# A change to a kernel

A Trainium2 kernel in raw Bass. Each change is traced through the code before it is run; then its result is given, and at the end why.

## The inputs

From the reference program:

~~~python
D_MODEL = 1024
BATCH = 1
SEQ = 256
DEPTH = 2
GRID_W = 64
CTX_LEN = 256
HEAD_DIM = 64
N_HEADS_A = 8
N_KV_A = 2
N_HEADS_B = 8
N_KV_B = 2
N_HEADS_N = 8
BRANCH_WIDTH = 8 * HEAD_DIM
N_BRANCHES = 3
Q_BLOCK = 128
WINDOW = 128
NA_ROWS = 8
NA_COLS = 16
ROPE_THETA = 10000.0
N_EXPERTS = 16
N_GROUPS = 4
EXPERTS_PER_GROUP = N_EXPERTS // N_GROUPS
TOP_K = 2
D_FF_EXPERT = 512
EPS = 1e-6
NEG_INF = -1e30
ATTN_SCALE = HEAD_DIM ** -0.5
IN_SPLITS = (N_HEADS_A * HEAD_DIM, N_KV_A * HEAD_DIM, N_KV_A * HEAD_DIM,
             N_HEADS_B * HEAD_DIM, N_KV_B * HEAD_DIM, N_KV_B * HEAD_DIM,
             N_HEADS_N * HEAD_DIM, N_HEADS_N * HEAD_DIM, N_HEADS_N * HEAD_DIM,
             N_BRANCHES * D_MODEL)
IN_COLS = sum(IN_SPLITS)
IN_OFFSETS = tuple(int(o) for o in np.cumsum(IN_SPLITS)[:-1])
kernel_name = 'hybrid_dit_parallel_attn_moe'
_drawn_inputs = setup_inputs
def setup_inputs(seed: int = 0) -> dict:
    key = jax.random.key(seed)
    ks = jax.random.split(key, 24)
    def nrm(k, shape, s):
        return jax.random.normal(k, shape, jnp.float32) * s
    return {
        'x': nrm(ks[0], (BATCH, SEQ, D_MODEL), 1.0),
        'c': nrm(ks[1], (BATCH, D_MODEL), 1.0),
        'ctx': nrm(ks[2], (BATCH, CTX_LEN, D_MODEL), 1.0),
        'c_ctx': nrm(ks[3], (D_MODEL,), 1.0),
        'w_mod': nrm(ks[4], (DEPTH, D_MODEL, 6 * D_MODEL), 0.5 * D_MODEL ** -0.5),
        'b_mod': nrm(ks[5], (DEPTH, 6 * D_MODEL), 0.02),
        'norm1': 1.0 + nrm(ks[6], (DEPTH, D_MODEL), 0.1),
        'norm2': 1.0 + nrm(ks[7], (DEPTH, D_MODEL), 0.1),
        'w_in': nrm(ks[8], (DEPTH, D_MODEL, IN_COLS), D_MODEL ** -0.5),
        'q_norm_a': 1.0 + nrm(ks[9], (DEPTH, HEAD_DIM), 0.1),
        'k_norm_a': 1.0 + nrm(ks[10], (DEPTH, HEAD_DIM), 0.1),
        'sink_b': nrm(ks[11], (DEPTH, N_HEADS_B), 1.0),
        'rpb_n': nrm(ks[12], (DEPTH, N_HEADS_N, 2 * NA_ROWS - 1, 2 * NA_COLS - 1), 0.5),
        'w_branch': nrm(ks[13], (DEPTH, N_BRANCHES, BRANCH_WIDTH, D_MODEL), BRANCH_WIDTH ** -0.5),
        'w_out': nrm(ks[14], (DEPTH, D_MODEL, D_MODEL), D_MODEL ** -0.5),
        'w_router': nrm(ks[15], (D_MODEL, N_EXPERTS), D_MODEL ** -0.5),
        'router_bias': nrm(ks[16], (N_EXPERTS,), 0.01),
        'w_e_gate': nrm(ks[17], (DEPTH, N_EXPERTS, D_MODEL, D_FF_EXPERT), D_MODEL ** -0.5),
        'w_e_up': nrm(ks[18], (DEPTH, N_EXPERTS, D_MODEL, D_FF_EXPERT), D_MODEL ** -0.5),
        'w_e_down': nrm(ks[19], (DEPTH, N_EXPERTS, D_FF_EXPERT, D_MODEL), D_FF_EXPERT ** -0.5),
        'final_norm': 1.0 + nrm(ks[20], (D_MODEL,), 0.1),
    }
def setup_inputs(seed=0):
    import zlib
    import numpy as np
    out = dict(_drawn_inputs(seed))
    spreads = {}
    factors = {'q_norm_a': 5.666, 'k_norm_a': 3.109, 'sink_b': 8.0}
    for name, (base, spread) in spreads.items():
        noise = np.random.default_rng([zlib.crc32(name.encode()), seed]).standard_normal(out[name].shape)
        drawn = base * np.exp(spread * noise) if base else spread * noise
        out[name] = jnp.asarray(drawn.astype(out[name].dtype))
    for name, factor in factors.items():
        out[name] = (out[name] * factor).astype(out[name].dtype)
    return out
~~~

## The kernel

This version passes the check below. Parts that the changes do not touch are left out, as marked.

~~~python
from contextlib import ExitStack
import concourse.bass as bass
from concourse import mybir
F32 = mybir.dt.float32
F16 = mybir.dt.float16
BF16 = mybir.dt.bfloat16
I32 = mybir.dt.int32
ALU = mybir.AluOpType
ACT = mybir.ActivationFunctionType
AX = mybir.AxisListType.X
P = 128
D = 1024
KD = D // P
L = 2
SEQ, CTX = 256, 256
NT = (SEQ + CTX) // P
NLAT = SEQ // P
DH = 64
# ... lines 19 to 23 left out
NE = 16
# ... lines 25 to 43 left out
A, B, N = range(NB)
# ... lines 45 to 49 left out
T_ROPES = T_ROPEC + NLAT * DH
T_IOTA = T_ROPES + NLAT * DH
T_RANK = T_IOTA + P
T_EBASE = T_RANK + NE
T_EPS = T_EBASE + NE
T_COLS = T_EPS + 1
# ... lines 56 to 65 left out
    nq = len(queries(l))
# ... lines 67 to 108 left out
def unit_uses(l):
# ... lines 110 to 113 left out
    i, nq = 0, len(queries(l))
    for n in range(NB):
        uses.append(((f"wb{n}", l), 1000 + i + 2 * nq - 1))
        for half in range(2):
            uses.append(((f"g{n}{half}", l), 1000 + i + nq - 1))
            for t in queries(l):
                uses += [(("mod", lm, j), 1000 + end) for lm, j, first, end in late_mods(l) if first == i]
# ... lines 121 to 123 left out
def plan_units():
    sections, landed, held, place = [], {}, {}, []
    total, last, done = [0] * SLOTS, [None] * SLOTS, [-SLOTS] * SLOTS
    for l in range(L):
        order, late = [], set()
        for key, end in unit_uses(l):
            slot = min(range(SLOTS), key=lambda s: (done[s], s))
            order.append((key, slot, last[slot], last[slot] in late))
            total[slot] += 16 * (2 if key[0] in ("kvab", "wb0", "wb1") else 1)
            landed[key] = (slot, total[slot])
            last[slot], done[slot] = key, end
            if end >= 1000:
                late.add(key)
        sections.append(order)
        freed = sorted(range(SLOTS), key=lambda s: (done[s], s))
# ... lines 139 to 144 left out
def build(nc, t_in, out):
# ... lines 146 to 151 left out
    with ExitStack() as es:
        def sb(name, shape, dt=F32):
            return es.enter_context(nc.sbuf_tensor(name + "_sb", shape, dt))
        def sem(name):
            return es.enter_context(nc.semaphore(name))
        ring = sb("ring", [P, SLOTS, KD, CW])
        X = sb("X", [P, NT, D])
        HT = sb("HT", [P, KD, NT * P])
        QR = sb("QR", [P, NB * 4 * NT * P])
        KR = sb("KR", [P, 6 * D])
        MB = sb("MB", [P, 4 * D + 8])
        WK = sb("WK", [P, 2 * D])
        tab = sb("tab", [P, T_COLS])
# ... lines 165 to 172 left out
        rstd = sb("rstd", [P, NT])
# ... lines 174 to 186 left out
        selh = sb("selh", [P, NT, NE], F16)
# ... lines 188 to 197 left out
        bank = [es.enter_context(nc.psum_tensor(f"bank{i}", [P, CW], F32)) for i in range(8)]
        ident = tab[:, T_IDENT:T_IDENT + P]
        WR = [ring[:, s] for s in range(SLOTS)]
        spare = [[W.rearrange("p (k n) -> p k n", k=KD // 2) for W in pair] for pair in (
            (X[:, NLAT:NT].rearrange("p a b -> p (a b)"), WK[:, :]),
# ... lines 203 to 211 left out
        modb = MB[:, 0:4 * D].rearrange("p (s a n) -> p s a n", s=2, a=2)
# ... lines 213 to 216 left out
        r_num, r_base, r_light, r_move, r_row, r_rank = (MB[:, 1024 + NE * i:1040 + NE * i] for i in range(6))
        r_fix = MB[:, 1120:1120 + 2 * NE].rearrange("p (i e) -> p i e", i=2)
        r_more = MB[:, 1280:1280 + NE * NE].rearrange("p (a b) -> p a b", a=NE)
        pick01 = MB[:, 2 * D:2 * D + 2 * NT * P].rearrange("p (e t j) -> p e t j", e=2, t=NT)
        r_pick = MB[:, 1792:1792 + 2 * NT].rearrange("p (t e) -> p t e", t=NT)
# ... lines 222 to 252 left out
        h2n = [QR[:, D * t:D * t + D] for t in range(NT)]
# ... lines 254 to 267 left out
        ygat = [[W[:, at + D * k:at + D * k + D] for k in range(2)]
                for W, at in ((HTf, 2 * D), (QR, 2 * D), (QR, 0), (KR, 2 * D))]
        add_bank = [(bank[i], bank[i + 1]) for i in (0, 2, 2, 6)]
        w_in_slot = [sem(f"w_in_slot{s}") for s in range(SLOTS)]
        w_in_spare = [sem(f"w_in_spare{j}") for j in range(2)]
        tab_in = sem("tab_in")
        const_in = sem("const_in")
        x_in = sem("x_in")
        ctx_in_x = sem("ctx_in_x")
        c_in = sem("c_in")
        late_in = [[sem(f"late_in{l}_{i}") for i in range(2)] for l in range(L)]
        acc_ready = sem("acc_ready")
        acc_used = sem("acc_used")
        gq_in = sem("gq_in")
        vec_in = sem("vec_in")
        vec_tr = sem("vec_tr")
        vec_ready = sem("vec_ready")
        raw_row = sem("raw_row")
        row_tr = sem("row_tr")
        mod_col = sem("mod_col")
        h_mod = sem("h_mod")
        cT_ready = sem("cT_ready")
        mod_mm = sem("mod_mm")
        mod_row = sem("mod_row")
        mod_store = [sem(f"mod_store{i}") for i in range(4)]
        modb_in = sem("modb_in")
        gout_in = sem("gout_in")
        sq_done = sem("sq_done")
# ... lines 296 to 301 stand in the diff
        proj_mm = sem("proj_mm")
        hsq_done = sem("hsq_done")
        hms_done = sem("hms_done")
        hrt_done = sem("hrt_done")
        v_used = sem("v_used")
        nat_ready = sem("nat_ready")
        nat_tr = sem("nat_tr")
        nat_copied = sem("nat_copied")
        qk_mm = sem("qk_mm")
        bias_in = [sem(f"bias_in{i}") for i in range(NBIAS)]
        bias_ready = sem("bias_ready")
        nm_ready = sem("nm_ready")
        exp_done = sem("exp_done")
        p_norm = sem("p_norm")
        pt_tr = sem("pt_tr")
        pt_copied = sem("pt_copied")
        pv_mm = sem("pv_mm")
        o_copied = sem("o_copied")
        gate_mm = sem("gate_mm")
        branch_mm = sem("branch_mm")
        sig_ready = sem("sig_ready")
        merged = sem("merged")
        y_tr = sem("y_tr")
        y_copied = sem("y_copied")
        out_mm = sem("out_mm")
        x_att = sem("x_att")
        col2_in = sem("col2_in")
        col2_tr = sem("col2_tr")
# ... lines 330 to 337 left out
        sel_ready = sem("sel_ready")
        pos_mm = sem("pos_mm")
# ... lines 340 to 342 left out
        pick_ready = sem("pick_ready")
# ... lines 344 to 368 left out
        def releases(key):
            if key[0] == "mod":
                _, l, j = key
# ... lines 372 to 374 left out
                return acc_ready, before(half_mods, phase) + 1 + next(
                    end for *block, first, end in late_mods(phase) if block == [l, j])
            if key[0] == "expert":
                _, l, s = key
# ... lines 379 to 381 left out
            name, l = key
# ... lines 383 to 396 left out
        def _(eng):
            def source(key):
                if key[0] == "mod":
                    return [(slice(0, CW), t_in["w_mod"][key[1], :, CW * key[2]:CW * key[2] + CW])]
                name, l = key
# ... lines 402 to 410 left out
            def load(key, slot, prev):
                if prev is not None:
                    eng.wait_ge(*releases(prev))
                if key[0] in ("wb0", "wb1"):
                    src = t_in["w_branch"][key[1], int(key[0][2])].rearrange("(g j d) n -> g d j n", g=2, d=DH)
# ... lines 416 to 418 left out
                if key[0] == "wb2":
                    src = t_in["w_branch"][key[1], N].rearrange("(k p) n -> p k n", p=P)
                    eng.dma_start(wdown[slot], src).then_inc(w_in_slot[slot], 16)
                    return
                for cols, src in source(key):
                    src = src.rearrange("(p k) n -> p k n" if key[0] == "mod" else "(k p) n -> p k n", p=P)
# ... lines 425 to 455 left out
            def load_biases(l):
                pairs = att_pairs(l)
                first = before(att_pairs, l) + pairs.index((N, 0, 0))
                eng.wait_ge(nat_copied, NAT[l])
                for n in range(NLAT * H):
                    if n >= NBIAS:
                        eng.wait_ge(nm_ready, 2 * first + n - NBIAS + 1)
                    load_bias(l, n)
            for l in range(L):
                biased_yet = False
                for i, (key, slot, prev, late) in enumerate(sections[l]):
# ... lines 467 to 471 left out
                    if key == ("qa", 1):
                        for t in range(NT):
                            eng.wait_ge(ygat_in[t], 32)
                    load(key, slot, prev)
# ... lines 476 to 508 left out
        def _(eng):
            dma = eng.dma_start
            def load_bmod(l, dst, first, done):
                n = dst.shape[-1]
                dma(dst, t_in["b_mod"][l, CW * first:CW * first + n].unsqueeze(0).broadcast_to([2, n])).then_inc(done, 16)
            def load_norm(l, done):
                dma(norm_row, t_in["norm2"][l].unsqueeze(0).broadcast_to([2, D])).then_inc(done, 16)
# ... lines 516 to 521 left out
            def load_modb(l, first):
                for s in range(2):
                    for a, part in ((0, first + 1), (1, first)):
                        dma(modb[:, s, a], mod_d[l, s, part * D:(part + 1) * D].unsqueeze(0).broadcast_to([P, D]))\
# ... lines 526 to 534 left out
            dma(sink[:, :, :], t_in["sink_b"].unsqueeze(0).broadcast_to([P, L, H])).then_inc(const_in, 16)
            dma(rbias[:, :], t_in["router_bias"].unsqueeze(0).broadcast_to([P, NE])).then_inc(const_in, 16)
            dma(wr[:, :, :], t_in["w_router"].rearrange("(k p) e -> p k e", p=P)).then_inc(const_in, 16)
            def load_gout(l, part):
                for s in range(2):
                    dma(gout[:, s], mod_d[l, s, part * D:(part + 1) * D].unsqueeze(0).broadcast_to([P, D]))\
                        .then_inc(gout_in, 16)
            for l in range(L):
                nq = len(queries(l))
                M0, M = before(att_pairs, l), len(att_pairs(l))
                for i, name in enumerate(("q_norm_a", "k_norm_a")):
                    dma(gq[:, i], t_in[name][l].unsqueeze(0).broadcast_to([P, DH])).then_inc(gq_in, 16)
                if l == 0:
                    eng.wait_ge(const_in, 80)
                eng.wait_ge(nat_copied, NAT[l])
                some = t_in["x"][:, 0:HALF].broadcast_to([first_row(l, NE) // HALF, HALF, D])
                dma(hs_d[l][0:first_row(l, NE)].rearrange("(c p) d -> c p d", p=HALF), some).then_inc(rows_set, 16)
                dma(y_d[l][first_row(l, NE - 1):first_row(l, NE)], t_in["x"][0, 0:HALF]).then_inc(rows_set, 16)
                for n in range(NLAT * H):
                    i = n % NBIAS
                    eng.wait_ge(bias_in[i], 32 * ((l * NLAT * H + n) // NBIAS + 1))
                    rows = bias[i].rearrange("c (i k) -> c i k", i=4)
                    window = masks[:, M_COLWIN:M_COLWIN + GRID_W].unsqueeze(1).broadcast_to([P, 4, GRID_W])
                    eng.tensor_tensor(rows, rows, window, ALU.add).then_inc(bias_ready, 1)
                eng.wait_ge(pv_mm, M0 + M)
                load_bmod(l, MB[0:2, D:4 * D], FIRST, late_in[l][0])
                load_norm(l, late_in[l][0])
                G0 = before(merge_jobs, l)
                eng.wait_ge(branch_mm, G0 + 2 * nq)
                load_bmod(l, QR[0:2, 0:D], NMOD - 2, late_in[l][1])
                for j in range(FIRST, NMOD):
                    store_mod(l, j)
                    if j == FIRST + 5:
                        for i in range(2, 6):
                            last = stored(l, FIRST + i)
                            eng.wait_ge(mod_store[last % 4], 16 * (last // 4 + 1))
                        for strm in range(2):
                            dma(col2_rows[2 * KD * strm:2 * KD * (strm + 1)],
                                mod_d[l, strm, 3 * D:5 * D].rearrange("(r p) -> r p", p=P)).then_inc(col2_in, 16)
                mod_stored(l)
                load_gout(l, 2)
# ... lines 576 to 581 stand in the diff
                load_gout(l, 5)
                for i in range(2):
                    eng.wait_ge(h2_store[i], 8 * (NT * l + nq))
                eng.wait_ge(rows_set, 32 * (l + 1))
                eng.wait_ge(slot_ready, l + 1)
                for t in range(nq):
                    for k in range(2):
                        eng.indirect_dma_start(hs_d[l], bass.IndirectOffsetOnAxis(ap=slot_i[:, k, t:t + 1], axis=0),
                                               h2n[t], None).then_inc(rows_put, 16)
                eng.wait_ge(rows_put, 32 * (NT * l + nq))
                def load_rows(q):
                    n = NE * l + q
                    rows = CAP if full_rows(l, q) else HALF
                    if q >= 2:
                        eng.wait_ge(hg_tr, n if q == 2 else n - 1)
                    dma(hg[q % 2][0:rows], hs_d[l][first_row(l, q):first_row(l, q) + rows]).then_inc(hg_in[q % 2], 16)
                load_rows(2)
                for q in range(NE - 1):
                    if q + 3 < NE:
                        load_rows(q + 3)
                    if l and q == 2:
                        eng.wait_ge(put_ready, 2)
                        dma(modb[:, 0, 0], t_in["final_norm"].unsqueeze(0).broadcast_to([P, D])).then_inc(const_in, 16)
                    n = NE * l + q
                    eng.wait_ge(yd_lo, n + 1)
                    eng.wait_ge(yd_hi, fulls(n + 1))
                    if full_rows(l, q):
# ... lines 609 to 644 left out
            for t in range(NLAT):
                eng.wait_ge(hn_ready, NT * 3 + NLAT + t + 1)
# ... lines 647 to 649 left out
        def _(eng):
# ... lines 651 to 653 left out
            eng.dma_start(tab[:, :], t_in["tab"]).then_inc(tab_in, 16)
            for t in range(NLAT):
                eng.dma_start(X[:, t], x[0, P * t:P * t + P]).then_inc(x_in, 16)
# ... lines 657 to 660 left out
            def norm_root(t, squares):
                nonlocal n_norm
                act(squares[t], X[:, t], ACT.Square, accum_out=ssq[:, t:t + 1]).then_inc(sq_done, 1)
                n_norm += 1
                eng.wait_ge(sq_done, n_norm)
                act(rms[:, t:t + 1], ssq[:, t:t + 1], ACT.Sqrt, bias=tab[:, T_EPS:T_EPS + 1], scale=1.0 / D)\
# ... lines 667 to 684 left out
            for l in range(L):
                nq = len(queries(l))
                if l == 0:
                    eng.wait_ge(tab_in, 16)
                    for s in range(2):
                        if s:
# ... lines 691 to 694 left out
                            for t in range(NLAT):
                                eng.dma_start(X[:, NLAT + t], ctx_in[0, P * t:P * t + P]).then_inc(ctx_in_x, 16)
# ... lines 697 to 712 left out
                def copy_nat(u, t):
                    nonlocal n_nat
# ... lines 715 to 865 left out
                act(hrt[:, 0:1], tab[:, T_EPS:T_EPS + 1], ACT.Sqrt)
# ... lines 867 to 870 left out
        def _(eng):
            tt, ts, stt = eng.tensor_tensor, eng.tensor_scalar, eng.scalar_tensor_tensor
            steps = [0]
            def link(ins):
                ins.then_inc(dve_step, 1)
                steps[0] += 1
                eng.wait_ge(dve_step, steps[0])
            def finish_row(j, row):
                part, half = divmod(j, 2)
                if part == 4:
                    link(row)
                    stt(mod_out(0, j), mod_out(0, j), 1.0, norm_row[:, CW * half:CW * half + CW], ALU.add, ALU.mult)\
# ... lines 883 to 888 left out
            def columns_of(l, j, sums):
# ... lines 890 to 894 left out
                b = vec[:, at:at + KD // 2].unsqueeze(1).broadcast_to(both)
                made = tt(dst, sums[:, 0:KD].rearrange("p (c s) -> p s c", s=2), b, ALU.add)
                if part:
                    link(made)
                    at = KD * l + KD // 2 * half
                    gain = vec[:, at:at + KD // 2].unsqueeze(1).broadcast_to(both)
                    made = stt(dst, dst, 1.0, gain, ALU.add, ALU.mult)
                made.then_inc(mod_col, 1)
            def modulated_in_place(strm, ks):
                eng.wait_ge(h_copied, 2 * NLAT * (strm + 1))
                for k in ks:
                    h = HT[:, k, NLAT * P * strm:NLAT * P * (strm + 1)]
                    ts(h, h, modc[:, 0, 1, strm, k:k + 1], modc[:, 0, 0, strm, k:k + 1], ALU.mult, ALU.add)\
                        .then_inc(h_mod, 1)
            def half_mod(l, i):
# ... lines 910 to 916 left out
                link(ts(a, WR[slot][:, 0], cT[:, 0, strm:strm + 1], None, ALU.mult))
                for k in range(1, KD - 1):
                    link(stt(a, WR[slot][:, k], cT[:, k, strm:strm + 1], a, ALU.mult, ALU.add))
                stt(a, WR[slot][:, KD - 1], cT[:, KD - 1, strm:strm + 1], a, ALU.mult, ALU.add).then_inc(acc_ready, 1)
            def late_rows(l, m):
                lm, j, first, end = late_mods(l)[m]
                if m == 0:
                    eng.wait_ge(late_in[l][0], 32)
                if j == NMOD - 2:
                    eng.wait_ge(late_in[l][1], 16)
                pair = (before(half_mods, l) + end) // 2
                eng.wait_ge(acc_used, pair + 1)
                if j < FIRST:
                    eng.wait_ge(mod_row, FIRST)
                    raw(lm, j, bank[6 + pair % 2])
                    return
                if j >= FIRST + 2:
                    last_use = stored(lm, j - 2)
                    eng.wait_ge(mod_store[last_use % 4], 16 * (last_use // 4 + 1))
                sums = [bank[6 + pair % 2][HALF * side:HALF * side + 2, :] for side in range(2)]
                row = mod_out(lm, j)
                if first < end:
                    link(tt(row, sums[1], bias_row(lm, j), ALU.add))
                    finish_row(j, tt(row, row, sums[0], ALU.add))
                else:
                    finish_row(j, tt(row, sums[end % 2], bias_row(lm, j), ALU.add))
            n_hn = 0
            n_norm = 0
            def inverse_root(t):
                nonlocal n_norm
# ... lines 947 to 959 stand in the diff
                if l or t >= 2:
                    eng.wait_ge(h_tr, NT * l + t - 1 if t >= 2 else NT)
                ts(hn[t % 2], X[:, t], rstd[:, t:t + 1], None, ALU.mult).then_inc(hn_ready, 1)
                n_hn += 1
            n_hsq, n_nat = 0, 0
            eng.wait_ge(vec_tr, 1)
            eng.tensor_copy(vec[:, :], bank[4][:, 0:VEC]).then_inc(vec_ready, 1)
            eng.wait_ge(vec_ready, 1)
            for i, j in enumerate(FIRST_ORDER):
                eng.wait_ge(mod_mm, 2 * (i + 1))
                raw(0, j, bank[j])
                if i == 0:
                    for t in range(NLAT):
                        scaled(0, t)
                else:
                    columns_of(0, FIRST_ORDER[i - 1], bank[FIRST_ORDER[i - 1]])
                if i == 2:
                    eng.wait_ge(mod_col, 2)
                    modulated_in_place(0, range(KD // 2))
            columns_of(0, FIRST_ORDER[-1], bank[FIRST_ORDER[-1]])
            eng.wait_ge(mod_col, FIRST)
            modulated_in_place(0, range(KD // 2, KD))
            for t in range(NLAT, NT):
                scaled(0, t)
            modulated_in_place(1, range(KD))
            for l in range(L):
                nq = len(queries(l))
# ... lines 987 to 989 left out
                def normed(pb, k, gain, scale_in_root):
                    nonlocal n_hsq
                    eng.wait_ge(hsq_done, n_hsq + 1)
                    link(eng.tensor_reduce(hss[:, 0:k], heads(hsq[:, 0:k * DH], k), AX, ALU.add))
                    if scale_in_root:
                        ts(hss[:, 0:k], hss[:, 0:k], DH * EPS, None, ALU.add).then_inc(hms_done, 1)
                    else:
                        ts(hss[:, 0:k], hss[:, 0:k], 1.0 / DH, EPS, ALU.mult, ALU.add).then_inc(hms_done, 1)
# ... lines 998 to 1001 left out
                    link(tt(o, heads(pb, k), hrs[:, 0:k].unsqueeze(2).broadcast_to([P, k, DH]), ALU.mult))
                    return o, gq[:, gain].unsqueeze(1).broadcast_to([P, k, DH])
                def rotate(v, k, t, dst, view):
                    r1, r2 = rope1[:, 0:k * DH], rope2[:, 0:k * DH]
                    cos = tab[:, T_ROPEC + DH * t:T_ROPEC + DH * t + DH].unsqueeze(1).broadcast_to([P, k, DH])
# ... lines 1007 to 1009 left out
                    for xx in range(2):
                        c0 = T_ROPES + DH * t + 32 * xx
                        sin = tab[:, c0:c0 + 32].rearrange("p (a i) -> p a i", a=2).unsqueeze(1)\
                            .broadcast_to([P, k, 2, 16])
# ... lines 1014 to 1022 left out
                for j, (u, t) in enumerate(proj_jobs(l)):
# ... lines 1024 to 1049 left out
                    elif u == "qb":
                        if t < NLAT:
                            link(ts(hn_a, pb[:, :], DH ** -0.5, None, ALU.mult))
                            last = rotate(hn_a, H, t, dst, pair_view)
                        else:
                            last = ts(pair_view(dst, False), pair_view(pb[:, :], True), DH ** -0.5, None, ALU.mult)
                    elif u == "qn":
                        last = ts(dst, pb[:, :], DH ** -0.5, None, ALU.mult)
# ... lines 1058 to 1067 left out
                for s in range(M + 2):
                    d = s - 2
                    if 0 <= d < M:
# ... lines 1071 to 1076 left out
                        for side in range(2):
                            ts(probs[i + side][:, w], probs[i + side][:, w], rcp[:, i + side:i + side + 1], None,
                               ALU.mult).then_inc(p_norm, 1)
                    if s < M:
                        b, t, j = pairs[s]
                        p = M0 + s
                        first = 0 if t < NLAT else SEQ
                        if s >= 3 and biased(b, t):
                            eng.wait_ge(pt_tr, 2 * p - 4)
                        for side in range(2):
# ... lines 1087 to 1090 left out
                            if not biased(b, t):
                                eng.tensor_reduce(nm, bk[:, first:CW], AX, ALU.max, negate=True).then_inc(nm_ready, 1)
                                continue
                            dst, m1, m2 = probs[i], mx[:, i:i + 1], mx2[:, i:i + 1]
                            if b == B:
                                eng.tensor_copy(dst[:, CW:CW + 1], sink[:, l, h:h + 1])
                                k, add, start = slice(first, CW), M_BAND + CW * (t % NLAT), sink[:, l, h:h + 1]
                                add = masks[:, add + first:add + CW]
# ... lines 1099 to 1107 left out
                            ts(nm, m1, -1.0, None, ALU.mult).then_inc(nm_ready, 1)
# ... lines 1109 to 1133 left out
                        link(tt(sg[i % 2], sg[i % 2], bank[2 + i % 2][:, :], ALU.mult))
                        tt(y, y, sg[i % 2], ALU.add).then_inc(merged, 1)
                for pair in range(len(merge_jobs(l)) // 2 - 1, halves // 2):
                    for m in ends[pair]:
                        late_rows(l, m)
                eng.wait_ge(merged, before(merge_jobs, l) + len(merge_jobs(l)))
                eng.wait_ge(col2_tr, l + 1)
                link(eng.tensor_copy(col2.rearrange("p s a k -> p (s a k)"), bank[3][:, 0:4 * KD]))
                for strm in range(2):
                    wide = [P, KD, NE]
                    shift, scale = (col2[:, strm, a].unsqueeze(2).broadcast_to(wide) for a in range(2))
                    made = xT0[:, strm, 0:KD * NE].rearrange("p (k e) -> p k e", k=KD)
                    tt(wrg[:, strm], wr[:, :, :], scale, ALU.mult).then_inc(wrg_ready, 1)
                    link(tt(made, wr[:, :, :], shift, ALU.mult))
                    ins = eng.tensor_reduce(r_part[:, strm], made.rearrange("p k e -> p e k"), AX, ALU.add)
                ins.then_inc(shift_part, 1)
                eng.wait_ge(shift_mm, l + 1)
                link(eng.tensor_copy(r_shift.rearrange("p s e -> p (s e)"), bank[3][:, 4 * KD:4 * KD + 2 * NE]))
                eng.wait_ge(gout_in, 32 * (2 * l + 1))
                for i, (t, half) in enumerate(out_jobs(l)):
                    n = before(out_jobs, l) + i
                    s = 0 if t < NLAT else 1
                    cols = slice(CW * half, CW * half + CW)
                    eng.wait_ge(out_mm, n + 1)
                    made = bank[i % 3][:, :]
                    link(tt(made, made, gout[:, s, cols], ALU.mult))
                    tt(X[:, t, cols], X[:, t, cols], made, ALU.add).then_inc(x_att, 1)
# ... lines 1161 to 1167 stand in the diff
                R = [P, nq, NE]
                sc, sel, key, o1, o2, pos = (v[:, 0:nq] for v in (r_sc, r_sel, r_key, r_o1, r_o2, r_pos))
                m, m2 = r_m[:, 0:nq], r_n[:, 0:nq]
                for t in range(nq):
                    last = t == nq - 1
                    if t == 0 or last:
                        eng.wait_ge(router_mm, 2 * l + 1 + last)
                    src = bank[2 * nq % 3][:, 0:NE] if last else bank[3][:, NE * t:NE * t + NE]
                    ins = stt(sc[:, t], src, rstd[:, t:t + 1], r_shift[:, t // NLAT], ALU.mult, ALU.add)
                ins.then_inc(logit_ready, 1)
                eng.wait_ge(score_ready, l + 1)
                link(tt(sel, sc, rbias[:, :].unsqueeze(1).broadcast_to(R), ALU.add))
                def groups(v):
                    return v.rearrange("p t (g e) -> p (t g) e", g=NG)
                def tiles(v):
                    return v.rearrange("p (t g) k -> p t (g k)", t=nq)
                g4, pr, pk = groups(sel), r_pair[:, 0:nq * NG], r_pk[:, 0:nq * NG]
                def other(v, i, k):
                    return v[:, :, i:i + 1].broadcast_to([P, nq * NG, k])
                tt(pr[:, :, 0:3], g4[:, :, 1:4], other(g4, 0, 3), ALU.add)
                tt(pr[:, :, 3:5], g4[:, :, 2:4], other(g4, 1, 2), ALU.add)
                link(tt(pr[:, :, 5:6], g4[:, :, 2:3], g4[:, :, 3:4], ALU.add))
                link(eng.tensor_reduce(m, tiles(pr), AX, ALU.max))
                link(tt(tiles(pk), tiles(pr), bc(m, NG * 6), ALU.is_equal))
                link(stt(tiles(pk), tab[:, T_IOTA:T_IOTA + NG * 6].unsqueeze(1).broadcast_to([P, nq, NG * 6]), -float(P),
                         tiles(pk), ALU.add, ALU.mult))
                link(eng.tensor_reduce(m, tiles(pk), AX, ALU.min))
                link(tt(tiles(pk), tiles(pk), bc(m, NG * 6), ALU.is_equal))
                both, half_key, sent = groups(key), groups(o2), groups(selh[:, 0:nq])
                tt(half_key[:, :, 0:1], pk[:, :, 0:1], pk[:, :, 1:2], ALU.add)
                tt(half_key[:, :, 1:3], pk[:, :, 0:2], other(pk, 3, 2), ALU.add)
                link(tt(half_key[:, :, 3:4], pk[:, :, 2:3], pk[:, :, 4:5], ALU.add))
# ... lines 1200 to 1206 stand in the diff
                eng.tensor_copy(first_of[:, :, 2:3], pk[:, :, 5:6])
                ts(first_of[:, :, 3:4], pk[:, :, 0:1], 0.0, None, ALU.mult)
                ts(second_of[:, :, 0:1], pk[:, :, 0:1], 0.0, None, ALU.mult)
# ... lines 1210 to 1232 stand in the diff
                link(eng.tensor_reduce(rank_of, more, AX, ALU.add))
                ts(r_light[:, 2:NE], rank_of, float(HEAVY[l]), None, ALU.is_ge)
                row, base, later = r_row[:, 2:NE], r_base[:, 2:NE], r_fix[:, 0, 2:NE]
                if l == 0:
                    fixes = [(r_fix[:, i, 2:NE], rows) for i, rows in enumerate((-HALF, CAP))]
                    for i, rank_at in enumerate((HEAVY[l] - 1, NE - 4)):
                        ts(fixes[i][0], rank_of, float(rank_at), float(fixes[i][1]), ALU.is_equal, ALU.mult)
                    link(ts(row, rank_of, 2.0 * CAP, 2.0 * CAP, ALU.mult, ALU.add))
                    link(stt(row, r_light[:, 2:NE], -float((2 * HEAVY[l] - 1) * CAP), row, ALU.mult, ALU.add))
                    link(stt(row, fixes[0][0], float(CAP // HALF), row, ALU.mult, ALU.add))
                    link(tt(row, row, fixes[1][0], ALU.add))
                else:
                    top = r_fix[:, 1, 2:NE], r_num[:, 2:NE]
                    for i in range(2):
                        ts(top[i], rank_of, float(i), None, ALU.is_equal)
                    link(ts(later, rank_of, float(SECOND_FULL[0]), None, ALU.is_ge))
                    link(stt(later, rank_of, float(SECOND_FULL[1] - 1), later, ALU.is_ge, ALU.add))
                    link(ts(row, rank_of, float(CAP), None, ALU.mult))
                    link(stt(row, later, float(CAP), row, ALU.mult, ALU.add))
                    for i, q in enumerate(SECOND_FULL):
                        link(stt(row, top[i], float(CAP * (q - i)), row, ALU.mult, ALU.add))
                taken = sel[:, 0, 2:NE]
                link(tt(more, row.unsqueeze(1).broadcast_to(square), ebase[:, 2:NE].unsqueeze(2).broadcast_to(square),
                        ALU.is_equal))
                link(tt(more, more, ebase[:, 2:NE].unsqueeze(1).broadcast_to(square), ALU.mult))
                link(eng.tensor_reduce(taken, more, AX, ALU.add))
                ts(order[:, 2:NE], taken, 1.0 / CAP, None, ALU.mult).then_inc(order_ready, 1)
                if l == 0:
                    pair = CAP + HALF
                    link(ts(base, rank_of, float(pair), 2.0 * CAP, ALU.mult, ALU.add))
                    link(stt(base, r_light[:, 2:NE], float(CAP - HEAVY[l] * pair), base, ALU.mult, ALU.add))
                    for fix, _ in fixes:
                        link(tt(base, base, fix, ALU.add))
                else:
                    link(ts(base, rank_of, float(HALF), 2.0 * HALF, ALU.mult, ALU.add))
                    link(stt(base, later, 2.0 * HALF, base, ALU.mult, ALU.add))
                    for i, q in enumerate(SECOND_FULL):
                        link(stt(base, top[i], float(first_row(l, q) - (2 + i) * HALF), base, ALU.mult, ALU.add))
                link(stt(pos, first, float(HALF), per_expert(r_light), ALU.is_ge, ALU.mult))
                link(stt(posm[:, 0:nq], pos, float(CAP - HALF), first, ALU.mult, ALU.add))
                stt(r_move, ebase, float(first_row(l, NE) - PASS), r_base, ALU.add, ALU.subtract)
                link(ts(pos, posm[:, 0:nq], float(CAP), None, ALU.is_ge))
                for r in range(2, NT):
                    link(stt(pos, posm[:, 0:nq], float(CAP * r), pos, ALU.is_ge, ALU.add))
                v = r_key[:, 0:nq]
                link(stt(v, pos, float(PASS - CAP), posm[:, 0:nq], ALU.mult, ALU.add))
                link(stt(pos, pos, 0.5, per_expert(r_move), ALU.is_ge, ALU.mult))
                link(tt(v, v, pos, ALU.add))
                link(tt(v, v, per_expert(r_base), ALU.add))
                pick = [P, 2, nq, NE]
                link(tt(r_two[:, :, 0:nq], v.unsqueeze(1).broadcast_to(pick), r_o12[:, :, 0:nq], ALU.mult))
                link(eng.tensor_reduce(slotf[:, :, 0:nq], r_two[:, :, 0:nq], AX, ALU.add))
                eng.tensor_copy(slot_i[:, :, 0:nq], slotf[:, :, 0:nq]).then_inc(slot_ready, 1)
                link(stt(r_light, r_light, float(CAP - HALF), held_by, ALU.mult, ALU.add))
                link(eng.tensor_reduce(cnt[:, :], r_light, AX, ALU.max))
                link(tt(pos, o1, o2, ALU.add))
                link(stt(posm[:, 0:nq], posm[:, 0:nq], 1.0, pos, ALU.add, ALU.mult))
                link(ts(posm[:, 0:nq], posm[:, 0:nq], -1.0, None, ALU.add))
                link(tt(r_two[:, :, 0:nq], sc.unsqueeze(1).broadcast_to(pick), r_o12[:, :, 0:nq], ALU.mult))
# ... lines 1292 to 1296 left out
                iota = tab[:, T_IOTA:T_IOTA + P]
# ... lines 1298 to 1300 left out
                link(ts(held_last, slots, float(last_row), None, ALU.is_ge))
                link(stt(held_last, slots, float(last_row + HALF), held_last, ALU.is_lt, ALU.mult))
# ... lines 1303 to 1308 left out
                link(ts(r_rel[:, 0:nq], r_rel[:, 0:nq], -float(last_row), None, ALU.add))
                for t in range(nq):
                    ins = ts(put[:, t].rearrange("p (k j) -> p k j", k=2),
                             iota[:, 0:HALF].unsqueeze(1).broadcast_to([P, 2, HALF]),
                             r_rel[:, t:t + 1], r_share[:, t:t + 1], ALU.is_equal, ALU.mult)
# ... lines 1314 to 1362 left out
                def add_stored(t):
                    eng.wait_ge(ygat_in[t], 32 * (l + 1))
                    y0, y1 = ygat[t]
                    if l:
                        link(stt(X[:, t], y0, r_w[:, t, 0:1], X[:, t], ALU.mult, ALU.add))
                        link(stt(X[:, t], y1, r_w[:, t, 1:2], X[:, t], ALU.mult, ALU.add))
                        return
                    link(ts(y0, y0, r_w[:, t, 0:1], None, ALU.mult))
                    link(stt(y0, y1, r_w[:, t, 1:2], y0, ALU.mult, ALU.add))
                    link(tt(y0, y0, gout[:, t // NLAT], ALU.mult))
                    link(tt(X[:, t], X[:, t], y0, ALU.add))
# ... lines 1374 to 1378 left out
                with eng.If(most > CAP):
# ... lines 1380 to 1384 left out
                    with eng.Fori(0, NT - 1) as r:
                        ts(posm[:, 0:nq], posm[:, 0:nq], -float(CAP), None, ALU.add).then_inc(q["step"], 1)
                        with eng.Fori(0, NE) as e:
                            n = r * NE + e
                            eng.wait_ge(q["step"], r + 1)
                            for t in range(nq):
                                ins = ts(sp_oh[:, t], iota, posm[:, t, bass.ds(e, 1)], None, ALU.is_equal)
# ... lines 1392 to 1416 left out
                def add_last(t):
                    eng.wait_ge(add_mm, NT * l + t + 1)
                    for half in range(2):
# ... lines 1420 to 1423 left out
                        ins = tt(X[:, t, cols], X[:, t, cols], made, ALU.add)
                    ins.then_inc(x_moe, 1)
                    eng.wait_ge(x_moe, NT * l + t + 1)
                if l == 0:
                    for t in range(NT):
                        add_stored(t)
                        if t:
                            scaled(1, t - 1)
                        add_last(t)
                    scaled(1, NT - 1)
# ... lines 1434 to 1437 left out
            for t in range(NLAT):
                inverse_root(t)
                stt(hn[t], X[:, t], rstd[:, t:t + 1], modb[:, 0, 0], ALU.mult, ALU.mult).then_inc(hn_ready, 1)
        @block.tensor
        def _(eng):
            mm = eng.matmul
            def arrived(key):
                slot, n = landed[key]
# ... lines 1446 to 1454 left out
            def transpose_x(l, t):
                nonlocal n_h
# ... lines 1457 to 1459 left out
                eng.wait_ge(hn_ready, NT + n_h + 1)
# ... lines 1461 to 1466 left out
            def transpose_h(t, src):
                nonlocal n_h
                eng.wait_ge(hn_ready, n_h + 1)
# ... lines 1470 to 1508 left out
            for l in range(L):
# ... lines 1510 to 1519 left out
                def transpose_nat(u):
                    nonlocal n_nat
# ... lines 1522 to 1669 left out
                def transpose_raw(t, half):
# ... lines 1671 to 1674 left out
                    transposes(X[:, t, CW * half:CW * half + CW], bank[4 + 2 * (t % 2) + half], 4).then_inc(xr_tr, 1)
# ... lines 1676 to 1683 left out
                for i, (t, half) in enumerate(out_jobs(l)):
# ... lines 1685 to 1692 left out
                    if i == 0:
                        eng.wait_ge(shift_part, l + 1)
                        mm(bank[3][:, 4 * KD:4 * KD + 2 * NE], unit[:, 1:2].broadcast_to([P, P]),
# ... lines 1696 to 1703 left out
                eng.wait_ge(const_in, 80)
                router(nq - 2).then_inc(router_mm, 1)
                transpose_raw(nq - 1, 1)
                eng.wait_ge(x_att, before(out_jobs, l) + 2 * nq - 2)
                router(nq - 1).then_inc(router_mm, 1)
                eng.wait_ge(sel_ready, l + 1)
                ones = tabh[:, H_ONE:H_ONE + P]
                for t in range(nq):
                    for t2 in range(t + 1):
                        mm(bank[1][:, NE * t:NE * t + NE], ones if t2 < t else tabh[:, H_PRE:H_PRE + P],
                           selh[:, t2], start=(t2 == 0), stop=(t2 == t))
                for t in range(nq):
                    ins = mm(bank[1][:, NE * nq:NE * nq + NE], ones, selh[:, t], start=(t == 0), stop=(t == nq - 1))
                ins.then_inc(pos_mm, 1)
                base = {s: held[l, s][1] for s in range(SLOTS)}
                def copies(n):
                    return n + fulls(n)
                def rows_of(src, q, dst, count):
                    if full_rows(l, q):
                        return transposes(src, dst, count)
                    for k in range(count):
                        ins = mm(dst[:, HALF * k:HALF * k + HALF], src[0:HALF, P * k:P * k + P],
                                 ident[0:HALF, 0:HALF], start=True, stop=True, is_transpose=True)
                    return ins
                def transpose_rows(q):
                    n = NE * l + q
                    if n:
# ... lines 1731 to 1736 stand in the diff
                                         pick01[:, q, t], start=(t == 0), stop=(t == nq - 1))
                        ins.then_inc(hg_tr, 1)
                        return
                    eng.wait_ge(hg_in[q % 2], 16 * (q // 2 + (NE // 2 - 1) * l))
                    if full_rows(l, q):
                        for g in range(2):
                            ins = transposes(hg[q % 2][:, CW * g:CW * g + CW], bank[6 + g], 4)
                    else:
                        ins = rows_of(hg[q % 2], q, bank[6], KD)
                    ins.then_inc(hg_tr, 1)
                def weights(q, j):
                    if l and j < 2 and q % 3 == 2:
                        eng.wait_ge(w_in_spare[j], 32 * (q // 3 + 1))
                        return [spare[j][k // (KD // 2)][:, k % (KD // 2)] for k in range(KD)]
                    three = l and j < 2
                    slot = place[l][3 * (q % 3 if three else q % 2) + j]
                    eng.wait_ge(w_in_slot[slot], base[slot] + 16 * (q // (3 if three else 2) + 1))
                    return [(wdown if j == 2 else WR)[slot][:, k] for k in range(4 if j == 2 else KD)]
                def up_gate(q):
                    n = NE * l + q
                    eng.wait_ge(hgT_copied, copies(n + 1))
                    gate, up = weights(q, 0), None
                    if n:
                        eng.wait_ge(silu_done, n)
                        eng.wait_ge(ea_ready, n)
                    if full_rows(l, q):
                        for k in range(KD):
# ... lines 1764 to 1859 left out
def tables():
    import numpy as np
    tab = np.zeros((P, T_COLS), np.float32)
    masks = np.zeros((P, M_COLS), mybir.dt.np(BF16))
    tab[:, T_IDENT:T_IDENT + P] = np.eye(P)
# ... lines 1865 to 1870 left out
    for t in range(NLAT):
        rows = slice(P * t, P * t + P)
        tab[:, T_ROPEC + DH * t:T_ROPEC + DH * t + DH] = np.stack([cos[rows]] * 2, axis=2).reshape(P, DH)
        tab[:, T_ROPES + DH * t:T_ROPES + DH * t + DH] = np.stack([-sin[rows], sin[rows]], axis=1).reshape(P, DH)
# ... lines 1875 to 1881 left out
    tab[:, T_IOTA:T_IOTA + P] = np.arange(P)
    tab[:, T_RANK:T_RANK + NE] = NE - np.arange(NE)
    tab[:, T_EBASE:T_EBASE + NE] = CAP * np.arange(NE)
    tab[:, T_EPS] = EPS
# ... lines 1886 to 1889 left out
    return tab, masks, tabh
def kernel(**inputs):
# ... lines 1892 to 1898 left out
    arrays["tab"], arrays["masks"], arrays["tabh"] = tables()
# ... lines 1900 to 1905 left out
~~~

## The check

Each version is built for the chip and then run in the instruction-level simulator with its race detector on. The run must end, and the outputs must be finite and agree with the reference within bounds. A version can fail by a data race, a semaphore race, a deadlock, NaN or inf, wrong values, a read of memory that it has not written, or a refusal by the build. The simulator fills memory that was never written with NaN and refuses most reads of bytes that still belong to an earlier tile.

## Change 1, to the kernel above

~~~diff
--- before.py
+++ after.py
@@ -296,6 +296,7 @@
         rms_done = sem("rms_done")
         dve_step = sem("dve_step")
         hn_ready = sem("hn_ready")
+        last_scaled = sem("last_scaled")
         h_tr = sem("h_tr")
         h_copied = sem("h_copied")
         h2_store = [sem(f"h2_store{i}") for i in range(2)]
@@ -576,6 +577,9 @@
                 eng.wait_ge(acc_used, before(half_mods, l + 1) // 2)
                 load_modb(l, 3)
                 for t in range(nq):
+                    if l == 1 and t == NLAT - 1:
+                        eng.wait_ge(last_scaled, 1)
+                        eng.tensor_tensor(h2n[t], h2n[t], modb[:, 0, 1], ALU.add).then_inc(hn_ready, 1)
                     eng.wait_ge(hn_ready, NT * (2 * l + 1) + t + 1)
                     dma(h2_d[l][P * t:P * t + P], h2n[t]).then_inc(h2_store[t % 2], 16)
                 eng.wait_ge(x_att, before(out_jobs, l) + 2 * nq)
@@ -947,13 +951,17 @@
                 n_norm += 1
                 eng.wait_ge(rms_done, n_norm)
                 link(eng.reciprocal(rstd[:, t:t + 1], rms[:, t:t + 1]))
-            def modulated(t, dst):
+            def modulated(t, dst, shift_elsewhere):
                 nonlocal n_hn
                 s = 0 if t < NLAT else 1
                 inverse_root(t)
-                link(stt(dst, X[:, t], rstd[:, t:t + 1], modb[:, s, 0], ALU.mult, ALU.mult))
+                scaled = stt(dst, X[:, t], rstd[:, t:t + 1], modb[:, s, 0], ALU.mult, ALU.mult)
+                n_hn += 1
+                if shift_elsewhere:
+                    scaled.then_inc(last_scaled, 1)
+                    return
+                link(scaled)
                 tt(dst, dst, modb[:, s, 1], ALU.add).then_inc(hn_ready, 1)
-                n_hn += 1
             def scaled(l, t):
                 nonlocal n_hn
                 inverse_root(t)
@@ -1161,7 +1169,7 @@
                     if half == 1:
                         if t == 0:
                             eng.wait_ge(modb_in, 64 * (l + 1))
-                        modulated(t, h2n[t])
+                        modulated(t, h2n[t], l == 1 and t == nq - 1)
                 eng.wait_ge(x_att, before(out_jobs, l) + 2 * nq)
                 def bc(v, k):
                     return v.unsqueeze(2).broadcast_to([P, nq, k])
@@ -1200,7 +1208,24 @@
                 tt(sent[:, :, 0:2], half_key[:, :, 0:2], pk[:, :, 2:5:2], ALU.add)
                 tt(sent[:, :, 2:4], half_key[:, :, 2:4], other(pk, 5, 2), ALU.add).then_inc(sel_ready, 1)
                 eng.wait_ge(sel_ready, l + 1)
-                link(eng.tensor_copy(key, selh[:, 0:nq]))
+                eng.tensor_copy(key, selh[:, 0:nq])
+                def per_expert(v):
+                    return v.unsqueeze(1).broadcast_to(R)
+                ebase = tab[:, T_EBASE:T_EBASE + NE]
+                first = bank[1][:, 0:nq * NE].rearrange("p (t e) -> p t e", t=nq)
+                held_by = bank[1][:, nq * NE:nq * NE + NE]
+                free = NE - 2
+                more, rank_of = r_more[:, 0:free, 0:free], r_rank[:, 2:NE]
+                square = [P, free, free]
+                eng.wait_ge(pos_mm, l + 1)
+                link(stt(r_pick[:, 0:nq], first[:, :, 0:2], 1.0, key[:, :, 0:2], ALU.add, ALU.mult))
+                for e in range(2):
+                        wide = [P, nq, P]
+                        stt(pick01[:, e, 0:nq], tab[:, T_IOTA:T_IOTA + P].unsqueeze(1).broadcast_to(wide), 1.0,
+                            r_pick[:, 0:nq, e].unsqueeze(2).broadcast_to(wide), ALU.add, ALU.is_equal)\
+                            .then_inc(pick_ready, 1)
+                eng.tensor_copy(r_base[:, 0:2], ebase[:, 0:2])
+                ts(r_light[:, 0:2], ebase[:, 0:2], 0.0, None, ALU.mult)
                 first_of, second_of = groups(o1), groups(o2)
                 eng.tensor_copy(first_of[:, :, 0:1], both[:, :, 0:1])
                 tt(first_of[:, :, 1:2], pk[:, :, 3:4], pk[:, :, 4:5], ALU.add)
@@ -1210,23 +1235,6 @@
                 eng.tensor_copy(second_of[:, :, 1:2], pk[:, :, 0:1])
                 tt(second_of[:, :, 2:3], pk[:, :, 1:2], pk[:, :, 3:4], ALU.add)
                 eng.tensor_copy(second_of[:, :, 3:4], both[:, :, 3:4])
-                def per_expert(v):
-                    return v.unsqueeze(1).broadcast_to(R)
-                ebase = tab[:, T_EBASE:T_EBASE + NE]
-                first = bank[1][:, 0:nq * NE].rearrange("p (t e) -> p t e", t=nq)
-                held_by = bank[1][:, nq * NE:nq * NE + NE]
-                free = NE - 2
-                more, rank_of = r_more[:, 0:free, 0:free], r_rank[:, 2:NE]
-                square = [P, free, free]
-                eng.tensor_copy(r_base[:, 0:2], ebase[:, 0:2])
-                ts(r_light[:, 0:2], ebase[:, 0:2], 0.0, None, ALU.mult)
-                eng.wait_ge(pos_mm, l + 1)
-                link(stt(r_pick[:, 0:nq], first[:, :, 0:2], 1.0, key[:, :, 0:2], ALU.add, ALU.mult))
-                for e in range(2):
-                        wide = [P, nq, P]
-                        stt(pick01[:, e, 0:nq], tab[:, T_IOTA:T_IOTA + P].unsqueeze(1).broadcast_to(wide), 1.0,
-                            r_pick[:, 0:nq, e].unsqueeze(2).broadcast_to(wide), ALU.add, ALU.is_equal)\
-                            .then_inc(pick_ready, 1)
                 link(stt(r_num, held_by, float(NE), tab[:, T_RANK:T_RANK + NE], ALU.mult, ALU.add))
                 link(tt(more, r_num[:, 2:NE].unsqueeze(1).broadcast_to(square),
                         r_num[:, 2:NE].unsqueeze(2).broadcast_to(square), ALU.is_gt))
@@ -1731,6 +1739,7 @@
                         eng.wait_ge(hgT_copied, copies(n))
                     if q < 2:
                         eng.wait_ge(pick_ready, 2 * l + q + 1)
+                        eng.wait_ge(hn_ready, NT * (2 * l + 1) + nq)
                         for k in range(KD):
                             for t in range(nq):
                                 ins = mm(bank[6 + k // 4][:, P * (k % 4):P * (k % 4) + P], h2n[t][:, P * k:P * k + P],
~~~

### Trace

1. The diff, hunk by hunk.
 - Semaphore `last_scaled` is added.
 - GpSimd, store loop of `h2n`: for `l == 1 and t == NLAT - 1` it waits for `last_scaled` and runs a `tensor_tensor` on `h2n[1]` and `modb[:, 0, 1]`, incrementing `hn_ready`.
 - Vector `modulated` gains `shift_elsewhere`; in that case the shift add is dropped and `scaled` increments `last_scaled`.
 - The call passes `l == 1 and t == nq - 1`.
 - Router block on Vector: the `link` around `tensor_copy(key, ...)` goes; the `pos_mm` wait, `r_pick`, `pick01`, `r_base[:, 0:2]` and `r_light[:, 0:2]` move ahead of the `first_of`/`second_of` writes.
 - TensorE `transpose_rows`, `q < 2`: an added wait on `hn_ready` for `NT * (2 * l + 1) + nq`.

2. Values of `hn_ready`. With `NT = 4`, layer 0 gives four increments from `scaled(0, t)` (4) and four from `modulated` (8). `scaled(1, t)` then brings it to 12. In layer 1 the vector loop takes `nq` tiles. GpSimd's last loop waits for `NT * 3 + NLAT + t + 1`, that is 15 and 16, so the `h2n` tiles of layer 1 account for two counts, 13 and 14, and `nq = 2`. Hence `t == NLAT - 1` and `t == nq - 1` name the same tile, 1.

3. Can two engines' increments of `hn_ready` be confused? Vector makes 13 for tile 0. GpSimd at `t = 0` waits for `NT * 3 + 1 = 13` before it reaches `t = 1`, so its own increment to 14 follows. Vector's next increment, 15, is in the final norm, after `add_last` has waited for `add_mm`. Layer 1's gathered rows pass through `transpose_rows` on TensorE, which now waits for 14 first. The count 14 therefore comes before 15. The order closes, as far as the printed lines show.

4. Deadlock? GpSimd's wait for `last_scaled` needs Vector's `modulated(1, ...)`, which needs `modb_in` at 128; the `load_modb(l, 3)` that feeds it is issued earlier on GpSimd. TensorE's wait for 14 needs only that GpSimd add. Before the add, GpSimd waits for `hn_ready` 13, not for any expert work. No cycle appears.

5. Operands of the GpSimd add: `h2n[1]` is a slice of `QR`, `modb[:, 0, 1]` a slice of `MB`, both SBUF, fp32. GpSimd may not touch PSUM, and none is touched. `h2n[1]` is written by Vector's `stt(...)`, completed by `last_scaled`. The `modb` load is seen by Vector's `eng.wait_ge(modb_in, 64 * (l + 1))` before that `stt`, so it is ordered before the add too. The store of `h2n[1]` and the later indirect DMA follow the wait for 14. The reads close.

6. Who writes `modb[:, 0, 1]` after the add, and does that writer wait for it? `modb = MB[:, 0:4 * D].rearrange("p (s a n) -> p s a n", s=2, a=2)`, so `modb[:, 0, 1]` is columns 1024 to 2047. The router's scratch lies in the same columns: `r_num, r_base, r_light, ...` are `MB[:, 1024 + NE * i:1040 + NE * i]`, i.e. 1024 to 1119; `r_fix` is 1120 to 1151; `r_more` 1280 to 1535; `r_pick` `MB[:, 1792:...]`. Before the change Vector made both the read and these writes, in its own order with links. Now the read is GpSimd's.

7. Vector's path from `modulated(1, ...)` to its first write there, all printed. It waits for `x_att` (its own increments), `router_mm`, `score_ready`, `sel_ready` (its own) and `pos_mm`. Then it writes `r_pick`, `r_base[:, 0:2]`, `r_light[:, 0:2]`, and further on `r_num` and `more`. None of these waits names `hn_ready` 14.
 Does one carry it indirectly? `pos_mm` comes from matmuls after `eng.wait_ge(sel_ready, l + 1)`, and the new wait on `hn_ready` is in `transpose_rows`, defined and run after `pos_mm`. `router` is driven by `x_att`, whose increments are on Vector; the logits are formed from `rstd` and `r_shift`, not from `h2n`. The lines that make `score_ready` on ScalarE are left out, but its printed input is `logit_ready`, from Vector. No printed line orders the GpSimd read before Vector's write of `r_pick` at columns 1792 onward. The engines are unsynchronized processors except through semaphores, as the Trainium skill's page "Trainium Architecture — The Big Picture" says. The suspicion stands: an unordered write after read.

8. The removed `link`. Before: `link(eng.tensor_copy(key, selh[:, 0:nq]))`. After: the copy carries no increment, and the next Vector instructions are `eng.wait_ge(pos_mm, l + 1)` and `link(stt(r_pick[:, 0:nq], first[:, :, 0:2], 1.0, key[:, :, 0:2], ...))`, which reads `key`. Does `pos_mm` cover the copy? Its matmuls wait only for `sel_ready`, incremented by the `tt(sent[:, :, 2:4], ...)` in front of the copy. So the count can arrive with the copy's write unconfirmed. The Trainium skill's page "VectorE: DVE Perf Modes" states that the drain does not make a same-engine read-after-write safe; a semaphore, or an intervening Vector instruction, is what removes the stale read there. Neither stands between these two: a wait is handled by the sequencer alone. This happens in both layers, starting at layer 0. It is a second unordered pair, and it is met earlier in the run.

9. The rest of the moved block. `pick01` reads `r_pick` after its `link`. `first_of` reads `both`, a view of `key`, after that same link, which follows the copy in the queue. `half_key` lies in `o2`; its reads by the two `sent` writes are finished at `eng.wait_ge(sel_ready, l + 1)` before `second_of` overwrites them. The writes `r_base[:, 0:2]` and `r_light[:, 0:2]` are followed by `link(stt(r_num, ...))` before their use. These close.

10. TensorE's reads of `h2n` for `q < 2` in layer 0 wait for `hn_ready >= 8`, all from Vector; in layer 1 for 14, which includes the GpSimd add. That closes.

11. Weighing. Two unordered pairs remain: the `key` copy against the `r_pick` read on Vector, from layer 0, and the GpSimd read of `MB` columns 1024 to 2047 against Vector's scratch writes in layer 1. Both are accesses to the same SBUF bytes with no semaphore between them, and a race detector needs no unlucky timing to see them. The `key` pair is met first. The counts, the build and the progress of the run look sound. The forecast is a data race.

Verdict before the run: it fails with a data race (chance of passing: 4 in 100).

### Result

The version failed with a data race.

~~~text
RaceCondition: Single-core race (core 0)
READ(MB_sb) without proper synchronization with prior op WRITE(MB_sb) which is DVE instruction #851, but this READ is only synchronized with DVE instructions through #850.
Prior Instruction I-4655 : DVE TensorCopy wait:S[sel_ready]>=1 out=[dt.float32@MB_sb_set+128:[[4104, 128], [1, 64]]] in=[dt.float16@selh_sb_set:[[64, 128], [1, 64]]] 
Current Instruction I-4657 : DVE TensorScalarPtr wait:S[pos_mm]>=1 out=[dt.float32@MB_sb_set+1792:[[4104, 128], [1, 8]]] in=[dt.float32@bank1_set:[[512, 128], [16, 4], [1, 2]], 1, dt.float32@MB_sb_set+128:[[4104, 128], [16, 4], [1, 2]]] op0=AluOpType.add reverse0=False op1=AluOpType.mult reverse1=False apply_transpose=False is_tensor_scalar_addr=False is_scalar_tensor_tensor=True is_tensor_tensor_scan=False negate_second_output=False  update:S[dve_step]++1
~~~

## Trying a fix

Step 8 found it: DVE #851 is the `key` copy writing `MB_sb` at 128, while the `r_pick` read has DVE only through #850; `wait:S[pos_mm]>=1` does not cover the copy. Restore its `link`. Step 7's second pair needs a `hn_ready` wait on Vector, placed before all router scratch.

~~~diff
--- before.py
+++ after.py
@@ -1172,4 +1172,5 @@
                         modulated(t, h2n[t], l == 1 and t == nq - 1)
                 eng.wait_ge(x_att, before(out_jobs, l) + 2 * nq)
+                eng.wait_ge(hn_ready, NT * (2 * l + 1) + nq)
                 def bc(v, k):
                     return v.unsqueeze(2).broadcast_to([P, nq, k])
@@ -1209,5 +1210,5 @@
                 tt(sent[:, :, 2:4], half_key[:, :, 2:4], other(pk, 5, 2), ALU.add).then_inc(sel_ready, 1)
                 eng.wait_ge(sel_ready, l + 1)
-                eng.tensor_copy(key, selh[:, 0:nq])
+                link(eng.tensor_copy(key, selh[:, 0:nq]))
                 def per_expert(v):
                     return v.unsqueeze(1).broadcast_to(R)
~~~

The restored `link` confirms `key` before `r_pick` reads it. Vector's new wait is for 8 in layer 0, its own count, and 14 in layer 1, so the GpSimd read of `modb[:, 0, 1]` ends before scratch overwrites it. GpSimd needs only counts Vector has already raised, so no cycle appears. The risk left is an omitted line that touches `QR` or counts `hn_ready`; a pass is likely. Chance of passing: 88 in 100.

The patched version passed the check.

The passing check confirms the restored `link`. Neither hunk ran alone, so the second race stays unproven, and the patched version was not run on a chip. The patch cures the copy and orders step 7's pair. The wait stands ahead of the first printed write to those columns, `r_pick`; where `r_sel`, `r_pk` and some other scratch lie is left out. "before all router scratch" is false: `r_part` and `r_shift` are written earlier.

## Why change 1 failed

A wait covers a write only when the write comes before the increments that it counts. The Trainium skill's page "VectorE: DVE Perf Modes" says the drain does not make a same-engine read-after-write safe. Before the change, `link` made Vector wait on `dve_step` for this copy before its first reader, the `first_of` copy of `both`; other Vector instructions stood between the copy and the `r_pick` read.

On a chip the ordering is equally absent, and no semaphore or Vector instruction lies between. The copy and the layer's 14 matmuls both become ready at `sel_ready`, so the small copy has likely landed by then. Harm is unclear; not run.

The trace in hindsight. The forecast was right, and step 8 decided it. The recounts hold: `hn_ready` 8 and 14, `modb_in` 128, `r_pick` from column 1792. Step 7's pair was not reached by the failing run, so no run shows it as a fault. The patched version orders it: Vector waits for `hn_ready` 14 in layer 1 before its logits, and so before `r_pick`, while the shift add stays on GpSimd. Steps 3 and 7 rested partly on left-out lines, among them the layer 1 end of the Vector program and the maker of `score_ready`. Step 7 calls the path to Vector's first write there "all printed", but the places of `r_sc`, `r_sel`, `r_pk` and other scratch written on it are left out, so `r_pick` is only the first such write that the printed lines show.

To carry over. When moved code closes the gap after a Vector write whose `link` is dropped, check that the next reader's wait counts an increment ordered after that write's completion, or that an explicit drain stands between the two. A wait on TensorE's `pos_mm`, started by the earlier `sel_ready`, does not cover the copy.
